# A change to a kernel

A Trainium2 kernel in raw Bass. Each change is traced through the code before it is run; then its result is given, and at the end why.

## The inputs

From the reference program:

~~~python
D_MODEL = 1024
BATCH = 1
SEQ = 256
DEPTH = 2
GRID_W = 64
CTX_LEN = 256
HEAD_DIM = 64
N_SLOTS = D_MODEL // HEAD_DIM
CONV_CH = D_MODEL // 2
CONV_W = 3
NA_HEADS = N_SLOTS // 2
NA_ROWS = 8
NA_COLS = 16
SWA_HEADS = N_SLOTS // 2
SWA_KV_HEADS = max(1, SWA_HEADS // 4)
SWA_WINDOW = 128
BLOCK = 128
DIFF_HEADS = N_SLOTS // 4
D_FF = 256 * math.ceil(8 * D_MODEL / 3 / 256)
N_EXPERTS = 8
TOP_K = 2
D_FF_EXPERT = D_FF // 2
ROPE_THETA = 10000.0
EPS = 1e-6
NEG = -1e30
N_EVEN = (DEPTH + 1) // 2
N_ODD = DEPTH // 2
NA_W = NA_HEADS * HEAD_DIM
EV_Q = 3 * CONV_CH + NA_W
EV_KV = 2 * NA_W
EV_OUT = CONV_CH + NA_W
C_Q = SWA_HEADS * HEAD_DIM
C_KV = SWA_KV_HEADS * HEAD_DIM
D_QK = DIFF_HEADS * 2 * HEAD_DIM
D_V = DIFF_HEADS * 2 * HEAD_DIM
OD_Q = C_Q + D_QK
OD_KV = 2 * C_KV + D_QK + D_V
OD_OUT = C_Q + D_V
NORM_EPS = 1e-6
D_FF_2 = 2816
CONV_CH_2 = 1024
CONV_WIDTH = 31
SSM_D_INNER = 1024
SSM_HEAD_DIM = 64
SSM_HEADS = SSM_D_INNER // SSM_HEAD_DIM
SSM_GROUPS = 2
def setup_inputs(seed=0):
    out = dict(first_inputs(seed))
    for name, value in second_inputs(seed + 1).items():
        if name != "x":
            out[name + "_2"] = value
    return out
def setup_inputs(seed=0):
    import zlib
    import numpy as np
    out = dict(_drawn_inputs(seed))
    spreads = {}
    factors = {'ev_q_g': 8.0,
     'ev_k_g': 8.0,
     'ev_rpb': 8.0,
     'od_cq_g': 8.0,
     'od_ck_g': 8.0,
     'od_sink': 8.0,
     'od_dq_g': 6.592,
     'od_dk_g': 3.808,
     'od_lam_q1': 2.892,
     'od_lam_k2': 4.086,
     'od_subln_g': 3.364,
     'conv_dw_b_2': 2.708,
     'conv_ln_b_2': 5.211,
     'ssm_conv_b_2': 3.173}
    for name, (base, spread) in spreads.items():
        noise = np.random.default_rng([zlib.crc32(name.encode()), seed]).standard_normal(out[name].shape)
        drawn = base * np.exp(spread * noise) if base else spread * noise
        out[name] = jnp.asarray(drawn.astype(out[name].dtype))
    for name, factor in factors.items():
        out[name] = (out[name] * factor).astype(out[name].dtype)
    return out
~~~

## The kernel

This version passes the check below. Parts that the changes do not touch are left out, as marked.

~~~python
from contextlib import ExitStack
import concourse.bass as bass
from concourse import mybir
import numpy as np
F32 = mybir.dt.float32
F32R = mybir.dt.float32r
ACT = mybir.ActivationFunctionType
ALU = mybir.AluOpType
AX = mybir.AxisListType
P = 128
TOK = 256
NT = TOK // P
D = 1024
KD = D // P
N = 512
# ... lines 16 to 21 left out
EXPERTS = 8
# ... lines 23 to 29 left out
        self.turn = None
        self.per = 0
    def at(self, ahead=0):
# ... lines 33 to 51 left out
        self.eng, self.sem, self.plan, self.key, self.n = eng, sem, plan, key, 0
    def put(self, ins, name=None):
        ins.then_inc(self.sem, 1)
        self.n += 1
        for each in name if isinstance(name, tuple) else (name,):
            if each:
                self.plan["new"][each] = (self.key, self.n)
        return ins
    def link(self, ins, name=None):
        self.put(ins, name)
        self.eng.wait_ge(self.sem, self.n)
def constants():
    i = np.arange(P)
    ident = np.eye(P)
    upto = (i[:, None] <= i[None, :]) * 1.0
    after = (i[:, None] > i[None, :]) * 1.0
# ... lines 68 to 73 left out
    before = np.broadcast_to((e[None, :] < e[:, None]).reshape(1, -1) * 1.0, (P, EXPERTS * EXPERTS))
    iota = np.broadcast_to(np.arange(TOK + 1) * 1.0, (P, TOK + 1))
    base = np.concatenate([ident, upto, after, lat, ctx, before, pick, iota], 1)
    tok = np.arange(TOK).reshape(NT, P).T
# ... lines 78 to 97 left out
def program(nc, a, out, plan):
# ... lines 99 to 102 left out
    def sem(name):
        if name not in sems:
            sems[name] = ctx.enter_context(nc.semaphore(name))
        return sems[name]
# ... lines 107 to 114 left out
    xhi = sb("xhi", [P, KD, TOK], F32R)
    xlo = sb("xlo", [P, KD, TOK], F32R)
    tmp = sb("tmp", [P, NT, D])
    gates = sb("gates", [P, 2, D])
# ... lines 119 to 122 left out
    ident, upto, after = kb[:, 0:P], kb[:, P:2 * P], kb[:, 2 * P:3 * P]
    pick_lat, pick_ctx = kb[:, 3 * P:4 * P], kb[:, 4 * P:5 * P]
    before = kb[:, 5 * P:5 * P + 64]
# ... lines 126 to 132 left out
    ss = sb("ss", [P, 96])
# ... lines 134 to 165 left out
    R_O = region("o", pl=([P, NT, OW], F32), pc=([P, NT, OW - OQ], F32), sq=([P, NT, QK], F32),
                 gain=([P, 4, HD], F32), qT=([P, 8, TOK], F32), kT=([P, 6, 2 * TOK], F32),
# ... lines 168 to 175 left out
    R_M = region("m", hhi=([P, FT, TOK], F32R), hlo=([P, FT, TOK], F32R), xmhi=([P, NT, D], F32R),
# ... lines 177 to 185 left out
    psum = [ctx.enter_context(nc.psum_tensor(f"bank{i}", [P, N], F32)) for i in range(8)]
    G, U, O, T = psum[0:2], psum[2:4], psum[4:6], psum[6:8]
# ... lines 188 to 209 left out
    gain_b2 = lambda l, s: cols[:, 0, 32 + 48 * l + 8 * s:40 + 48 * l + 8 * s]
# ... lines 211 to 226 left out
        def after(self, name):
            if not plan["dry"]:
                key, n = old[name]
                self.eng.wait_ge(sem(f"{key}_done"), n)
# ... lines 231 to 233 left out
    class Split:
# ... lines 235 to 261 left out
                    self.eng.wait_ge(sem("w_used"), twice(self.r, j - 3))
# ... lines 263 to 267 left out
        def step(self, between=None, urgent=False):
            ahead = self.until is None or self.r.n < self.until
            if ahead and not urgent:
                self.half(0)
            self.used.n += 1
            if between:
                self.eng.wait_ge(sem("w_used"), twice(self.used, 0))
                between()
            if ahead and urgent:
                self.half(0)
            if ahead:
                self.half(1)
                self.r.n += 1
            if self.beside:
                self.beside(self.steps)
                self.steps += 1
        def last(self, work):
            self.used.n += 1
            work(lambda: self.eng.wait_ge(sem("w_used"), twice(self.used, 0)))
# ... lines 287 to 289 left out
        def late(self, j):
            self.half(j)
            if j == 1:
                self.r.n += 1
# ... lines 294 to 299 left out
    class Use:
# ... lines 301 to 306 left out
        def tile_by_tile(self, xh, xl, k0, kt, n, banks, start, stop, mark=None):
            cut = 1 if kt == 2 else 2
            for t, bank in enumerate(banks):
# ... lines 310 to 312 left out
                tok = slice(t * P, t * P + P)
# ... lines 314 to 324 left out
                        ins.then_inc(sem("w_used"), 1)
# ... lines 326 to 328 left out
        def unit(self, xh, xl, k0, kt, n, banks, start, stop):
# ... lines 330 to 332 left out
            for j, (b0, b1) in enumerate(((0, cut), (cut, kt))):
# ... lines 334 to 338 left out
                for t, bank in enumerate(banks):
# ... lines 340 to 342 left out
                    for k in range(b0, b1):
                        tok = slice(t * P, t * P + P)
                        xk_h, xk_l = xh[:, k0 + k, tok], xl[:, k0 + k, tok] if xl is not None else None
                        wk = k - b0
                        first = start and k == 0
                        last = stop and k == kt - 1
                        nc.tensor.matmul(bank[:, 0:n], xk_h, whi[s][:, wk, 0:n], start=first, stop=False)
                        ins = nc.tensor.matmul(bank[:, 0:n], xk_h, wlo[s][:, wk, 0:n], start=False,
                                               stop=last and xl is None)
                        if xl is not None:
                            ins = nc.tensor.matmul(bank[:, 0:n], xk_l, whi[s][:, wk, 0:n], start=False,
# ... lines 354 to 364 stand in the diff
                            self.eng.wait_ge(sem("w_lo"), twice(self.r, 2 * u + j + 1))
                        for k in range(2 * j, 2 * j + 2):
                            w_h, w_l = whi[s][:, k - 2 * j, 0:n], wlo[s][:, k - 2 * j, 0:n]
                            nc.tensor.matmul(banks[t][:, 0:n], xh[:, k, tok], w_h, start=k == 0, stop=False)
                            nc.tensor.matmul(banks[t][:, 0:n], xh[:, k, tok], w_l, start=False, stop=False)
                            ins = nc.tensor.matmul(banks[t][:, 0:n], xl[:, k, tok], w_h, start=False, stop=k == 3)
                        if t == NT - 1:
                            ins.then_inc(sem("w_used"), 1)
                if t == 0:
                    ins.then_inc(sem("tile_out"), 1)
                    self.tiles_out += 1
            self.r.n += 2
# ... lines 377 to 415 left out
        for at, src in enumerate(units):
# ... lines 417 to 432 left out
    class FfnPe(Ffn):
# ... lines 434 to 456 left out
        def down(self, f, by_tile=False, also=None):
            ws = widths(f)
            last_tile = (len(ws) - 1) * 4
            for c, banks in enumerate((O, U)):
# ... lines 461 to 463 left out
                last = len(down_spans(f, c)) - 1
# ... lines 465 to 468 left out
                        self.s.tile_by_tile(hhi, hlo, k0, kt, N, banks, False, True, "tile_out")
# ... lines 470 to 476 left out
    class FfnAct(Ffn):
# ... lines 478 to 490 left out
        def pair(self, n, former, tile, roots=None):
            def silu():
# ... lines 493 to 495 left out
                for t in range(NT):
                    ins = nc.scalar.activation(sg[:, t, 0:n], G[t][:, 0:n], ACT.Silu,
                                               scale=row_root(t) if self.raw else 1.0)
# ... lines 499 to 504 left out
        def down(self, f, post=None):
            ws = widths(f)
            last = len(spans(f // P)) - 1
# ... lines 508 to 515 left out
    class FfnDve(Ffn):
# ... lines 517 to 545 left out
        def down(self, f, post=None):
            ws = widths(f)
            last = len(spans(f // P)) - 1
            for c, banks in enumerate((O, U)):
                def half_of_y():
                    if post:
                        post(c, banks).then_inc(sem("y_done"), 1)
# ... lines 553 to 556 left out
                for n, _ in enumerate(spans(f // P)):
                    if post and c and n == last:
                        def both():
                            done_()
                            self.eng.sem_inc(sem("y_done"), 1)
# ... lines 562 to 572 left out
    def dense(side, post=None, roots=None):
# ... lines 574 to 590 left out
    class Engine:
        def __init__(self, eng, key):
            self.eng, self.key = eng, key
            self.chain = Chain(eng, sem(f"{key}_done"), plan, key)
            self.put, self.link = self.chain.put, self.chain.link
            self.outs = Count()
        def after(self, *names):
            for name in names:
                if plan["dry"]:
                    continue
                key, n = old[name]
                self.eng.wait_ge(sem(f"{key}_done"), n)
# ... lines 603 to 612 left out
    def project_pe(e, s, xs, cols_, tag, extra=None, order=None, by_tile=False):
        for i, (c, n) in enumerate(blocks(cols_, order)):
            if e.outs.n >= 3:
                e.eng.wait_ge(sem("out_done"), e.outs.n - 2)
            total = sum(k for _, _, k in xs)
            done = 0
# ... lines 619 to 622 left out
                        s.tile_by_tile(xh, xl, k0, 4, n, banks, done == 0, True, "tile_out")
# ... lines 624 to 629 left out
    def project_act(e, s, k, cols_, to, extra=None, post=None, order=None, scale=None, roots=None, held=False):
        narrow_units(s, k, cols_, order)
        for i, (c, n) in enumerate(blocks(cols_, order)):
            banks = (G, U, O)[e.outs.n % 3]
            def take():
                if post:
                    post(c // N, banks)
                    e.eng.sem_inc(sem("out_done"), 1)
                    return
                if roots and i == 0:
                    roots()
                for t in range(NT):
                    ins = nc.scalar.activation(to(t, c, n), banks[t][:, 0:n], ACT.Copy,
                                               scale=scale(t) if scale else 1.0)
                ins.then_inc(sem("out_done"), 1)
            for u in range(k // P // 4):
                if post and c + N >= cols_ and u == k // P // 4 - 1:
                    s.last(lambda done: post(1, banks, done))
                    e.eng.sem_inc(sem("out_done"), 1)
                    continue
                final = held and u == k // P // 4 - 1 and i == len(blocks(cols_, order)) - 1
                if final and s.until is None:
                    s.open_step()
                    continue
                s.step(take if u == k // P // 4 - 1 and not final else None)
            e.outs.n += 1
            if extra:
                extra(i)
        return lambda t: nc.scalar.activation(to(t, c, n), banks[t][:, 0:n], ACT.Copy, scale=scale(t) if scale else 1.0)
    def project_dve(e, s, k, cols_, extra=None, post=None, order=None, opened=False):
        narrow_units(s, k, cols_, order)
        for i, (c, n) in enumerate(blocks(cols_, order)):
            banks = (G, U, O)[e.outs.n % 3]
            for u in range(k // P // 4):
                if post and c + N >= cols_ and u == k // P // 4 - 1:
                    s.last(lambda done: post(1, banks, done))
                    continue
                if opened and u == k // P // 4 - 1 and i == len(blocks(cols_, order)) - 1:
                    s.open_step()
                    continue
                s.step((lambda: post(c // N, banks)) if post and u == k // P // 4 - 1 else None)
            e.outs.n += 1
            if extra:
                extra(i)
# ... lines 674 to 701 left out
        pairs = [G, U, O]
# ... lines 703 to 705 left out
        banks = norm_banks(e, norm_kind(tag))
# ... lines 707 to 726 left out
    def norm_dve(e, src, tag, to=None, between=None):
        hi, lo = to or (xhi, xlo)
# ... lines 729 to 732 left out
        for b in range(4):
# ... lines 734 to 737 left out
            e.put(nc.vector.tensor_tensor(lo[:, sl, :].rearrange(flat), xf[:, sl, :].rearrange(flat),
                                          hi[:, sl, :].bitcast(F32).rearrange(flat), ALU.subtract),
                  (f"{tag}:x{b}", tag + ":x"))
    def norm_pe(e, tag, *deps):
        banks = norm_banks(e, norm_kind(tag))
        e.after(*deps)
        for t in range(NT):
            e.after(f"{tag}:xn{t}")
            for b in range(4):
                for k in range(2):
                    c = k * TOK + t * P
                    kk = 2 * b + k
                    ins = nc.tensor.transpose(banks[b][:, c:c + P], tmp[:, t, kk * P:kk * P + P], ident)
# ... lines 751 to 772 stand in the diff
            if not posted:
                turn(1, 1)
            e.after(f"{tag}:x01")
        s.needs[(0, 0)] = lambda: e.after(f"{tag}:x00")
# ... lines 777 to 785 stand in the diff
                                           ACT.Copy, scale=gain_(4 * half + k)), f"{tag}:hi{t}{half}")
        def squares(t):
            e.after(f"{of}:h{t}1")
            e.put(nc.scalar.activation(tmp[:, t, :], h[:, t, :], ACT.Square, scale=D ** -0.5, accum_out=row_root(t)),
                  f"{tag}:ss{t}")
        high(0, 0)
        if posted:
            high(0, 1)
            s.late(0)
        high(1, 0)
        if not posted:
            high(0, 1)
        if posted:
            s.late(1)
        squares(0)
        high(1, 1)
        squares(1)
    def raw_dve(e, s, tag, of, gain_, posted):
        banks = turn_banks(e, tag, posted)
        def low(t, half):
            e.after(f"{tag}:hi{t}{half}")
            for k in range(4):
                kk, tok = 4 * half + k, slice(t * P, t * P + P)
                e.put(nc.vector.scalar_tensor_tensor(out=xlo[:, kk, tok], in0=banks[t][half][:, k * P:k * P + P],
                                                     scalar=gain_(kk), in1=xhi[:, kk, tok].bitcast(F32),
                                                     op0=ALU.mult, op1=ALU.subtract), (f"{tag}:x{t}{half}", f"{tag}:x"))
        if not posted:
            moe_resid_dve(e, 0, 0)
            moe_resid_dve(e, 0, 1)
            low(0, 0)
            moe_resid_dve(e, 1, 0)
# ... lines 817 to 822 stand in the diff
        if posted:
            resid2_dve(e, of, 1, 1)
            s.late(0)
        low(1, 0)
        low(0, 1)
        if posted:
            s.late(1)
        low(1, 1)
    def raw_pool(e, tag):
        for t in range(NT):
            e.after(f"{tag}:ss{t}")
            e.link(nc.gpsimd.tensor_scalar(row_root(t), row_root(t), EPS, None, ALU.add))
            e.link(nc.gpsimd.tensor_tensor(row_root(t), row_root(t), mhalf[:, 0:1], ALU.pow), f"{tag}:root{t}")
    def follow(e, s, tag, pairs=4):
# ... lines 837 to 881 left out
        at = 0
# ... lines 883 to 914 left out
        part = 2 + 3 * g
# ... lines 916 to 930 left out
    def resid_half_dve(e, hh, tag, outs, c):
        e.after(tag + ":gate")
        e.eng.wait_ge(sem("out_done"), outs + c + 1)
# ... lines 934 to 936 left out
        for t in range(NT):
            e.eng.wait_ge(e.chain.sem, e.chain.n - 1)
            e.put(nc.vector.tensor_tensor(hh[:, t, rng], hh[:, t, rng], y[:, t, rng], ALU.add),
                  (f"{tag}:h{t}{c}",) + ((f"{tag}:h{t}", tag + ":h") if c else ()))
        e.eng.wait_ge(e.chain.sem, e.chain.n)
    def resid_scale_dve(e, tag, outs, c):
        e.after(tag + ":gate")
        e.eng.wait_ge(sem("out_done"), outs + c + 1)
# ... lines 945 to 947 left out
    def resid_add_dve(e, hh, tag, t):
        e.eng.wait_ge(e.chain.sem, e.chain.n)
# ... lines 950 to 953 left out
    def resid_dve(e, hh, tag, outs=None, banks=GATES):
        e.after(tag + ":gate")
        if outs is not None:
            e.eng.wait_ge(sem("out_done"), outs)
        else:
            e.link(nc.vector.tensor_copy(seed[:, 1:2], seed[:, 0:1]))
        for t in range(NT):
# ... lines 961 to 963 left out
            e.eng.wait_ge(e.chain.sem, e.chain.n)
# ... lines 965 to 1011 left out
    def late(l, st, chunk_, turn_=None):
        chunks, turn_at = LATE[l, st]
        def extra(i):
            for c in chunks.get(i, ()):
                chunk_(c)
            if turn_ and i == turn_at:
                turn_()
        return extra
# ... lines 1020 to 1026 left out
        for g, part in enumerate((2, 5)):
            side_load(e, gates[4:5, g, :], a["ada_b"][l:l + 1, part * D:part * D + D], f"late{l}")
    def mod_chunk_pe(e, s):
        if e.outs.n >= 3:
            e.eng.wait_ge(sem("out_done"), e.outs.n - 2)
        bank = (G, U, O)[e.outs.n % 3][0]
# ... lines 1033 to 1043 left out
    def mod_pe(e, s):
        e.after("spad")
        for n, c in enumerate(EARLY):
# ... lines 1047 to 1049 left out
            if n == 1:
                e.eng.wait_ge(sem("out_done"), 2)
# ... lines 1052 to 1056 left out
    def last_early_pe(e):
        e.eng.wait_ge(sem("out_done"), 4)
        e.put(column_products(EARLY_COLS[1], mr, EARLY[2:4]), "mod0:cols1")
        e.after("in_e0:x1")
    def late_pe(e, s, l, st):
        def turn_():
            e.eng.wait_ge(sem("out_done"), e.outs.n - 1)
# ... lines 1064 to 1066 left out
    def mod_chunk_act(e, s, c):
        bank = (G, U, O)[e.outs.n % 3][0]
        part, c0 = c // 2, c * N % D
# ... lines 1070 to 1072 left out
        def take():
            nc.scalar.activation(to, bank[0:4, :], ACT.Copy).then_inc(sem("out_done"), 1)
# ... lines 1075 to 1085 left out
    def first_norm_act(e, half):
        banks = norm_banks(e, "first")
        scale, shift = modulated(0, 0, 0)
# ... lines 1089 to 1097 left out
    def mod_columns_dve(e, i, gain, cols_, name, bank=None):
# ... lines 1099 to 1127 left out
    def cut_pair(e, name, b, of=None):
        of = xf if of is None else of
# ... lines 1130 to 1133 left out
    class Early:
# ... lines 1135 to 1137 left out
        def squares_act(self, e, t):
            e.put(nc.scalar.activation(self.rows(t), self.of[:, t, :], ACT.Square, scale=D ** -0.5,
                                       accum_out=row_root(t)), f"{self.tag}:ss{t}")
# ... lines 1141 to 1156 left out
            e.eng.wait_ge(sem("w_used"), twice(s.used, 0))
# ... lines 1158 to 1171 left out
        bank, n, adds = SC[i % 2], it["n"], it["adds"]
        ins = nc.tensor.matmul(bank[:, 0:n], it["q"], it["k"], start=True, stop=not adds)
# ... lines 1174 to 1191 left out
    def attn_pe(e, base, items, ready, *deps, turn=None, aside=None, tb=None, begun=False):
        e.after(*deps)
        last = len(items)
# ... lines 1195 to 1201 left out
        def outputs(i):
            e.eng.wait_ge(sem("probT_done"), tb + i + 1)
            if begun and i == 0:
                e.eng.wait_ge(sem("out_done"), e.outs.n)
# ... lines 1206 to 1241 left out
    def attn_act(e, base, items, also=None, tb=None, values=None, used=None):
        tb = base if tb is None else tb
        for i, it in enumerate(items):
# ... lines 1245 to 1247 left out
            if values and i == 2:
                e.eng.wait_ge(sem("w_used"), twice(used, 0))
                values(1).then_inc(sem("out_done"), 1)
# ... lines 1251 to 1255 left out
            nc.scalar.activation(prob[i % 2][:, 0:it["n"]], SC[i % 2][:, 0:it["n"]], ACT.Exp,
                                 bias=negm[:, i:i + 1], accum_out=den[:, i:i + 1]).then_inc(sem("exp_done"), 1)
# ... lines 1258 to 1264 left out
    def odd_attn_pe(e, s, base, items):
        last, place = len(items), odd_places(items)
# ... lines 1267 to 1286 left out
        for i in range(last):
            if i + 2 < last:
                scores(i + 2)
            if i == 0:
                e.eng.wait_ge(sem("out_done"), e.outs.n)
# ... lines 1292 to 1406 left out
        both = p_e[:, st, t, 1536:2560].rearrange("p (a h d) -> p a h d", a=2, d=HD)
# ... lines 1408 to 1424 left out
    def even_ctx_dve(e, i, outs):
        if i < NT:
            if i == 0:
                e.eng.wait_ge(sem("out_done"), outs)
# ... lines 1429 to 1444 left out
    def even_lat_act(e, i, outs):
# ... lines 1446 to 1451 left out
        if i in (6, 7):
            if i == 6:
                e.eng.wait_ge(sem("out_done"), outs + 3)
            even_squares_act(e, 0, i - 6)
    def even_ctx_act(e, i, outs):
        if i == 4:
            even_q_out(e, 0, T)
        if i == 6:
            e.eng.wait_ge(sem("out_done"), outs + 3)
# ... lines 1461 to 1477 left out
    def even_ctx_pe(e, i):
# ... lines 1479 to 1491 left out
        if i == 4:
            e.after("convT0", "qk_e:1")
            e.put(turn_pairs(T, rows_(1), 2048), "kT_ps1")
            e.eng.wait_ge(sem("out_done"), e.outs.n - 1)
# ... lines 1496 to 1566 left out
    pl, pc, sq, gain, qTo, kTo, band, rope, unit_, gcos, gsin, gcol = (
# ... lines 1568 to 1576 left out
    def odd_out_pe(e, s, last_turn, last_out):
        follow(e, s, "cat_o")
        def between():
            e.after("cat_o:x1")
            last_turn()
# ... lines 1582 to 1594 left out
    def odd_out_act(e, s):
        def take():
            for t in range(NT):
                ins = nc.scalar.activation(y[:, t, 0:N], OUT_BANKS[0][t][:, :], ACT.Copy)
            ins.then_inc(sem("out_done"), 2)
# ... lines 1600 to 1604 left out
    def odd_resid_dve(e, s):
        e.outs.n += 2
        def work(done):
            e.after("res_o:gate")
            e.eng.wait_ge(sem("out_done"), e.outs.n)
            for t in range(NT):
                e.put(nc.vector.tensor_tensor(y[:, t, 0:N], y[:, t, 0:N], U[0][:, :], ALU.mult))
            e.eng.wait_ge(e.chain.sem, e.chain.n)
# ... lines 1613 to 1664 left out
        e.link(nc.vector.scalar_tensor_tensor(out=c, in0=c, scalar=lame[:, 0:1], in1=den[:, n - 1:n],
                                              op0=ALU.mult, op1=ALU.mult))
        own, other = rows4[(i - 1) % 4], rows4[i % 4]
        e.put(nc.vector.scalar_tensor_tensor(out=other, in0=other, scalar=c, in1=own,
                                             op0=ALU.mult, op1=ALU.add), f"merged{i}")
# ... lines 1670 to 1703 left out
    def odd_products_dve(e, t, parts):
# ... lines 1705 to 1714 left out
        e.eng.wait_ge(e.chain.sem, e.chain.n)
    def odd_keys_pool(e):
        quad = lambda ap: ap.rearrange("p (h a b c) -> p h a b c", a=2, b=2, c=16)
        e.after("lat keys out", "q_turned")
        for t in range(NT):
# ... lines 1720 to 1728 left out
            e.eng.wait_ge(e.chain.sem, e.chain.n)
# ... lines 1730 to 1734 left out
            e.eng.wait_ge(e.chain.sem, e.chain.n)
    def odd_turn_dve(e, t, hd, n):
        at = hd % 16 * HD
# ... lines 1738 to 1740 left out
        part = by_head(src[:, t, hd * HD:(hd + n) * HD])
# ... lines 1742 to 1747 left out
    def odd_q_act(e, i, outs):
# ... lines 1749 to 1753 left out
        if i == 4:
            e.eng.wait_ge(sem("out_done"), outs + 2)
            for t in range(NT):
                e.put(nc.scalar.activation(sq[:, t, 0:OQ], pl[:, t, 0:OQ], ACT.Square), f"sq_q{t}")
    def odd_q_dve(e, s, i, outs):
# ... lines 1759 to 1763 left out
        if i == 4:
            e.after("odd tables")
            e.eng.wait_ge(sem("out_done"), outs + 2)
# ... lines 1767 to 1775 left out
    def odd_k_act(e, i, outs):
        if i == 0:
            plan["new"]["lat keys out"] = ("out", outs)
            e.eng.wait_ge(sem("out_done"), outs)
# ... lines 1780 to 1789 left out
        if i == 3:
            e.eng.wait_ge(sem("out_done"), outs + 2)
# ... lines 1792 to 1850 left out
        pairs = [G, U, O]
        pairs.pop(last % 3)
        return pairs
    def odd_twins_pe(e):
        twins, _ = key_banks(e.outs.n)
        e.eng.wait_ge(sem("out_done"), e.outs.n)
# ... lines 1857 to 1928 left out
    def odd_also_act(e, s, i):
        if i == 2:
            e.eng.wait_ge(sem("w_used"), twice(s.used, 0))
            odd_values_act(e, e.outs.n - 1, 1).then_inc(sem("out_done"), 1)
# ... lines 1933 to 1979 left out
        own, at = diff_other[half][:, t * 2 * P:t * 2 * P + 2 * P], 4 * half + 2 * t
# ... lines 1981 to 2010 left out
    mhi, mlo, xmhi, xmlo, ohi, olo, sel, selT, mask, kept, turn, order, slot_of, weight, share, ids = R_M.values()
# ... lines 2012 to 2028 left out
    def moe_norm_act(e):
        rms_act(e, h, "moe", "res_o:h")
        for t in range(NT):
            e.after(f"moe:xT{t}0")
            for k in range(4):
                to, bank = moe_x(t, k)
                scale, shift = moe_scale(k)
                e.put(nc.scalar.activation(to, bank, ACT.Identity, bias=shift, scale=scale), f"moe:xf{t}{k}")
    def moe_norm_dve(e):
# ... lines 2038 to 2040 left out
        for t in range(NT):
            e.after(f"moe:xT{t}1")
            for k in range(4, KD):
                to, bank = moe_x(t, k)
                scale, shift = moe_scale(k)
# ... lines 2046 to 2060 left out
        at = lambda i: O[i // 2][:, 64 + 8 * i:72 + 8 * i]
# ... lines 2062 to 2099 left out
        e.link(nc.vector.scalar_tensor_tensor(out=kept[:, 0, :], in0=O[0][:, 64:72], scalar=float(EXPERTS),
                                              in1=kept[:, 1, :], op0=ALU.mult, op1=ALU.add))
# ... lines 2102 to 2158 left out
        banks = G
# ... lines 2160 to 2170 left out
        for banks, rows in ((G, xmhi), (T, xmlo)):
# ... lines 2172 to 2181 left out
        for banks, x_ in ((G, xhi), (T, xlo)):
# ... lines 2183 to 2198 left out
    def scatter_pe(e, i):
        w = wide(i)
        e.after(f"selT{i}")
        for c in range(2):
            for t in range(NT):
                bank = sum_banks(i)[c][t]
                for j in range(w):
                    for part in (ohi, olo):
                        first = j == 0 and part is ohi and i == DENSE
                        last = j == w - 1 and part is olo and i == EXPERTS - 1
# ... lines 2209 to 2320 left out
    def experts_dve(e, f):
# ... lines 2322 to 2332 left out
        for i in range(EXPERTS):
# ... lines 2334 to 2371 left out
            s.step(lambda: out_lo(0, O))
            s.step()
            s.step()
            s.step(lambda: out_lo(1, U), urgent=i == EXPERTS - 1)
            f.ys.n += 2
    def moe_resid_dve(e, c, t):
        part = slice(c * N, c * N + N)
        e.after(f"scattered{EXPERTS - 1}:{c}")
        e.link(nc.vector.tensor_tensor(y[:, t, part], y[:, t, part], sum_banks(EXPERTS - 1)[c][t][:, :], ALU.add))
        e.after(f"res_m:gate{c}")
# ... lines 2382 to 2392 stand in the diff
                e.eng.wait_ge(sem("tile_out"), s.tiles_out)
                sums(0, c, banks)
                done()
                sums(1, c, banks)
                return
            sums(0, c, banks)
            e.after(f"{tag}:y{c}")
            sums(1, c, banks)
        return post
    def post_dve(e, tag, i):
        def scaled(t, c, banks):
            return nc.vector.tensor_tensor(y[:, t, c * N:c * N + N], banks[t][:, :], gates[:, i % 2, c * N:c * N + N],
                                           ALU.mult)
        def post(c, banks, done=None):
            if done:
                e.after(f"{tag}:sum01")
                e.link(scaled(0, c, banks))
                resid2_dve(e, tag, 0, 0)
                resid2_dve(e, tag, 0, 1)
                e.after(f"{tag}:sum11")
                e.link(scaled(1, c, banks))
                done()
                resid2_dve(e, tag, 1, 0)
                return None
            e.after(f"{tag}:gain")
            e.put(scaled(1, c, banks), f"{tag}:y{c}")
            e.after(f"{tag}:sum0{c}")
            return scaled(0, c, banks)
        return post
    def resid2_dve(e, tag, t, half):
        if half == 0:
            e.after(f"{tag}:root{t}")
        part = slice(half * N, half * N + N)
        e.link(nc.vector.scalar_tensor_tensor(out=h[:, t, part], in0=y[:, t, part], scalar=ss[:, t:t + 1],
                                              in1=h[:, t, part], op0=ALU.mult, op1=ALU.add),
               (f"{tag}:h{t}{half}", tag + ":h"))
    def resid2_pool(e, tag, i, l, s_, dep, factor):
        if dep:
            e.after(dep)
        row = gates[:, i % 2, :]
# ... lines 2433 to 2442 stand in the diff
            e.link(nc.gpsimd.tensor_tensor(s_, s_, mhalf[:, 0:1], ALU.pow), f"{tag}:root{t}")
    def ffn2_weights(l, f):
        w = a["ffn_w1_2"][l, f]
        return w[:, 0:FF], w[:, FF:2 * FF], a["ffn_w2_2"][l, f]
    p_h, hpad, hid, xhead, headhi, headlo, mu, rstd = (
# ... lines 2448 to 2473 left out
        k, at = (PE_TILES[1], i) if i < 8 else (PE_TILES[0], i - 9)
        return [(k, j) for j in range(TAPS_A_STEP * at, TAPS_A_STEP * at + TAPS_A_STEP) if 0 <= j < TAPS]
    def early_conv_act(e, i, outs):
        if i in (4, 5):
            e.eng.wait_ge(sem("out_done"), outs + 2)
# ... lines 2479 to 2514 left out
    def xbc_pe(e):
        e.eng.wait_ge(sem("out_done"), e.outs.n)
# ... lines 2517 to 2531 left out
    def head_pe(e):
        e.after("head hi", "head lo")
        for t in range(NT):
            for k in range(KD):
                tok = slice(t * P, t * P + P)
# ... lines 2537 to 2544 left out
    def conv_taps_dve(e):
        for group in DVE_TILES:
            e.after(f"hpad{group[-1] // 2}")
            for j in range(TAPS):
                for k in group:
# ... lines 2550 to 2553 left out
                    else:
                        e.eng.wait_ge(e.chain.sem, e.chain.n - len(group) + 1)
# ... lines 2556 to 2559 left out
    def early_conv_dve(e, i, outs, taps):
        if i in (6, 8):
# ... lines 2562 to 2564 left out
            e.eng.wait_ge(sem("out_done"), outs + 3 + half)
# ... lines 2566 to 2593 left out
        for half in range(2):
# ... lines 2595 to 2626 left out
        for half in range(2):
# ... lines 2628 to 2663 left out
    def early_ssm_act(e):
        e.after("dt abs")
        e.link(nc.scalar.activation(ABS, ABS, ACT.Exp, scale=-1.0))
        e.link(nc.scalar.activation(ABS, ABS, ACT.Ln, bias=onec[:, 0:1]))
        e.link(nc.scalar.activation(srow2[:, 1, :], srow2[:, 1, :], ACT.Exp), "a exp")
        e.eng.wait_ge(sem("out_done"), e.outs.n)
# ... lines 2670 to 2708 left out
        for part, c in BY_HALF:
# ... lines 2710 to 2712 left out
        banks = (G, U, O)[(e.outs.n + c) % 3]
# ... lines 2714 to 2724 left out
    def hyb_out_act(e, s, post):
        s.step()
        first, second = ((G, U, O)[(e.outs.n + c) % 3] for c in range(2))
        def take():
            post(0, first)
            e.eng.sem_inc(sem("out_done"), 1)
# ... lines 2731 to 2734 left out
        e.eng.sem_inc(sem("out_done"), 1)
# ... lines 2736 to 2744 left out
    def ssm_pe(e, s):
# ... lines 2746 to 2754 left out
        for c in range(NT):
            for g in range(2):
                tok = slice(c * P, c * P + P)
# ... lines 2758 to 2810 left out
        e.link(nc.vector.scalar_tensor_tensor(out=DT.rearrange("p t h -> p (t h)"), in0=DT.rearrange("p t h -> p (t h)"),
                                              scalar=0.0, in1=ABS.rearrange("p t h -> p (t h)"),
                                              op0=ALU.max, op1=ALU.add))
        e.link(nc.vector.tensor_scalar(srow2[:, 1, :], srow2[:, 1, :], -1.0, None, ALU.mult))
        e.link(nc.vector.tensor_tensor(ADT, DT, a_step(srow2[:, 1, :]), ALU.mult), "adt")
    def conv4_dve(e, rows_):
        e.after("gpad")
        for j in range(4):
            for b in rows_:
# ... lines 2820 to 2823 left out
                else:
                    e.eng.wait_ge(e.chain.sem, e.chain.n - len(rows_) + 1)
# ... lines 2826 to 2892 left out
        part = lambda ap: ap[:, 0:4, t * P:t * P + P]
# ... lines 2894 to 2903 left out
    def dil_also_act(e, s, i):
        if i == DIL_HI:
            s.late(1)
        if i == 30:
            merge_act(e, 0)
        if i == A_TURN + 2:
            dil_turn_act(e, 0, PT[(A_TURN - 1) % 2])
    def dil_out_pe(e, s):
        def ready(t):
# ... lines 2913 to 2919 stand in the diff
    odd_rows = [gates[:, 1, :], hc[:, 1, :], p_a[:, 0, 0:D]]
    def dilated_query(b, odd):
        return odd_rows[b // 4][:, b % 4 * TOK:b % 4 * TOK + TOK] if odd else qTa[:, b, :]
    def dilated_items():
        items = []
# ... lines 2925 to 2948 left out
    def dil_act(e, i):
# ... lines 2950 to 2958 left out
        if i % 2 == 0 and 4 <= i < 4 + 2 * 6:
# ... lines 2960 to 2965 left out
            for b in range(2):
# ... lines 2967 to 2971 left out
                e.put(nc.scalar.activation(odd_rows[r][HD:P, 2 * b * TOK:2 * b * TOK + 2 * TOK], T[b][HD:P, :], ACT.Copy,
                                           scale=HD ** -0.5), f"dilqk{r}")
    def dil_pe(e, i):
        if 1 <= i <= 6:
            r = i - 1
            e.eng.wait_ge(sem("out_done"), e.outs.n - 1)
# ... lines 2978 to 3006 left out
    def merge_low_dve(e, base, t):
        e.eng.wait_ge(sem("exp_done"), base + 24 * (t + 1))
        e.eng.wait_ge(sem("max_done"), base + 24 * (t + 1))
        low = ss[:, t * 8:t * 8 + 8]
# ... lines 3011 to 3025 left out
        part = raw_out(t * 3 + g)
# ... lines 3027 to 3038 left out
        for half in range(2):
# ... lines 3040 to 3084 left out
        FF0.banks = (G, U, O)[(e.outs.n + 2) % 3]
# ... lines 3086 to 3096 left out
        FF0.banks = (G, U, O)[(outs + 2) % 3]
# ... lines 3098 to 3138 left out
    with ctx:
# ... lines 3140 to 3160 left out
                    sp.wait_ge(sem("dve_done"), n)
# ... lines 3162 to 3184 left out
                    sp.wait_ge(sem("dve_done"), n)
# ... lines 3186 to 3229 left out
        def _(act):
# ... lines 3231 to 3234 left out
            for name in ("silu_done", "turned_hi"):
                act.sem_inc(sem(name), 1)
# ... lines 3237 to 3244 left out
            for st in range(2):
# ... lines 3246 to 3254 left out
                if st:
                    act.sem_inc(sem("out_done"), 1)
# ... lines 3257 to 3261 left out
                if st:
                    act.sem_inc(sem("out_done"), 2)
# ... lines 3264 to 3269 left out
            if on(3):
                act.sem_inc(sem("out_done"), 2)
# ... lines 3272 to 3288 left out
            if on(5):
# ... lines 3290 to 3300 left out
                norm_act(e, y, "ssm", lambda k: cols[:, 1, 96 + k:97 + k], None, "ssm:h", between=s.step)
                hyb_out_act(e, s, post_act(e, s, "rh"))
            if on(6):
                for tag, l, g_, of, posted in (("a1", 0, 4, "rh", "proj"), ("b0", 1, 0, "ra1", "ffn")):
                    raw_act(e, s, tag, of, lambda k: gain_b2(l, g_)[:, k:k + 1], posted)
                    dense(f, post_act(e, s, "r" + tag), roots(tag))
                raw_act(e, s, "in_at", "rb0", lambda k: gain_b2(1, 2)[:, k:k + 1], "ffn")
                s.with_(lambda i: dil_act(e, i))
                values = project_act(e, s, D, QKV, lambda t, c, n: p_a[:, t, c:c + n], scale=row_root,
                                     roots=roots("in_at"), held=True)
                s.with_(None)
# ... lines 3312 to 3319 stand in the diff
            e = Engine(dve, "dve")
            s = Split(dve, False)
            f = FfnDve(dve, s)
            setup_dve(e)
            for name in ("product_ready", "turned_lo", "y_done"):
                dve.sem_inc(sem(name), 1)
# ... lines 3326 to 3387 left out
            if on(5):
# ... lines 3389 to 3399 left out
                hyb_out_dve(e, s, post_dve(e, "rh", 1))
            if on(6):
                for i, (tag, l, g_, of, posted) in enumerate((("a1", 0, 4, "rh", "proj"), ("b0", 1, 0, "ra1", "ffn"))):
                    raw_dve(e, s, tag, of, lambda k: gain_b2(l, g_)[:, k:k + 1], posted)
                    dense(f, post_dve(e, "r" + tag, 2 + i), roots(tag))
                raw_dve(e, s, "in_at", "rb0", lambda k: gain_b2(1, 2)[:, k:k + 1], "ffn")
                project_dve(e, s, D, QKV, opened=True)
                every, raw_take = dil_every(e, s, ATT0[4])
# ... lines 3408 to 3417 stand in the diff
        def _(pe):
            e = Engine(pe, "pe")
            s = Use(pe)
            f = FfnPe(pe, s)
            pe.sem_inc(sem("turned"), 1)
            setup_pe(e)
# ... lines 3424 to 3444 left out
            for st in range(2):
                e.eng.wait_ge(sem("out_done"), e.outs.n - (0 if st else 1))
# ... lines 3447 to 3457 left out
            if on(2):
                e.eng.wait_ge(sem("out_done"), e.outs.n)
# ... lines 3460 to 3493 left out
            if on(6):
                for tag, of, posted in (("a1", "rh", "proj"), ("b0", "ra1", "ffn")):
                    raw_pe(e, s, tag, of, posted)
                    dense(f)
                raw_pe(e, s, "in_at", "rb0", "ffn")
                def also(i):
                    dil_pe(e, i)
                    if i == QKV // N - 2:
                        s.needs[6] = lambda: s.between_tiles(lambda: attn_first_pe(
                            e, A_ITEMS, None, "dilqk2", "dilqk5", "masks", "qa last zeros"))
                project_pe(e, s, [(xhi, xlo, KD)], QKV, "in_at", also)
                e.eng.wait_ge(sem("out_done"), e.outs.n - 1)
                attn_pe(e, ATT0[4], A_ITEMS, lambda e, i: e.after(f"raw{i // 8 - 2}") if i % 8 == 0 and i >= 16
                        else None, "dilqk2", "dilqk5", "masks", "qa last zeros",
# ... lines 3508 to 3514 stand in the diff
    from concourse.bass_utils import run_bass_kernel_spmd as run
    arrays = {k: np.ascontiguousarray(v) for k, v in inputs.items()}
    arrays.update(constants())
    rows, width = TOK // 64, 64
    r, c = np.arange(rows), np.arange(width)
# ... lines 3520 to 3537 left out
~~~

## The check

Each version is built for the chip and then run in the instruction-level simulator with its race detector on. The run must end, and the outputs must be finite and agree with the reference within bounds. A version can fail by a data race, a semaphore race, a deadlock, NaN or inf, wrong values, a read of memory that it has not written, or a refusal by the build. The simulator fills memory that was never written with NaN and refuses most reads of bytes that still belong to an earlier tile.

## Change 1, to the kernel above

~~~diff
--- before.py
+++ after.py
@@ -354,11 +354,13 @@
                                                    stop=last)
                 ins.then_inc(sem("w_used"), 1)
             self.r.n += 1
-        def tiles_apart(self, xh, xl, n, pairs, ready):
+        def tiles_apart(self, xh, xl, n, pairs, ready, between):
             for t in range(NT):
                 ready(t)
                 tok = slice(t * P, t * P + P)
                 for u, banks in enumerate(pairs):
+                    if t and u:
+                        between()
                     for j in range(2):
                         s = (2 * (self.r.n + u) + j) % 4
                         if t == 0:
@@ -751,22 +753,27 @@
                 if t == NT - 1:
                     e.put(ins, f"{tag}:xT{b}")
     def turn_banks(e, tag, posted):
-        taken = {None: (), "ffn": (1,), "proj": ((e.outs.n - 1) % 3,)}[posted]
+        taken = {None: (), "ffn": (1,)}.get(posted, ((e.outs.n - 1) % 3,))
         first = e.outs.n % 3 if tag[:3] == "in_" else 0
         pair = next(i for i in (2, 0, 1) if i not in taken and i != first)
         return (G, U, O)[pair], T
+    def raw_turn_pe(e, tag, of, banks, t, half):
+        e.after(f"{of}:h{t}{half}")
+        for k in range(4):
+            ins = nc.tensor.transpose(banks[t][half][:, k * P:k * P + P],
+                                      h[:, t, (4 * half + k) * P:(4 * half + k) * P + P], ident)
+        e.put(ins, f"{tag}:xT{t}{half}")
     def raw_pe(e, s, tag, of, posted):
         banks = turn_banks(e, tag, posted)
+        assert tag != "b1" or banks == (O, T)
         def turn(t, half):
-            e.after(f"{of}:h{t}{half}")
-            for k in range(4):
-                ins = nc.tensor.transpose(banks[t][half][:, k * P:k * P + P],
-                                          h[:, t, (4 * half + k) * P:(4 * half + k) * P + P], ident)
-            e.put(ins, f"{tag}:xT{t}{half}")
-        ahead = ((0, 0), (0, 1), (1, 0)) if posted else ((0, 0), (1, 0))
+            raw_turn_pe(e, tag, of, banks, t, half)
+        ahead = {None: ((0, 0), (1, 0)), "apart": ()}.get(posted, ((0, 0), (0, 1), (1, 0)))
         for t, half in ahead:
             turn(t, half)
         def second_tile():
+            if posted == "apart":
+                turn(1, 0)
             turn(*((1, 1) if posted else (0, 1)))
             e.after(f"{tag}:x10")
         def second_half():
@@ -777,9 +784,23 @@
         s.needs[(1, 0)] = second_tile
         s.needs[(0, 4)] = second_half
         s.needs[(1, 4)] = lambda: e.after(f"{tag}:x11")
+    def raw_high_act(e, tag, banks, gains, t, half):
+        e.after(f"{tag}:xT{t}{half}")
+        for k in range(4 * half, 4 * half + 4):
+            e.put(nc.scalar.activation(xhi[:, k, t * P:t * P + P], banks[t][half][:, k % 4 * P:k % 4 * P + P],
+                                       ACT.Copy, scale=gains[:, k:k + 1]), f"{tag}:hi{t}{half}")
+    def raw_low_dve(e, tag, banks, gains, t, half):
+        e.after(f"{tag}:hi{t}{half}")
+        for k in range(4 * half, 4 * half + 4):
+            tok = slice(t * P, t * P + P)
+            e.put(nc.vector.scalar_tensor_tensor(out=xlo[:, k, tok], in0=banks[t][half][:, k % 4 * P:k % 4 * P + P],
+                                                 scalar=gains[:, k:k + 1], in1=xhi[:, k, tok].bitcast(F32),
+                                                 op0=ALU.mult, op1=ALU.subtract), (f"{tag}:x{t}{half}", f"{tag}:x"))
     def raw_act(e, s, tag, of, gain_, posted):
         banks = turn_banks(e, tag, posted)
         def high(t, half):
+            if posted == "apart" and t == 0:
+                return
             e.after(f"{tag}:xT{t}{half}")
             for k in range(4):
                 e.put(nc.scalar.activation(xhi[:, 4 * half + k, t * P:t * P + P], banks[t][half][:, k * P:k * P + P],
@@ -817,6 +838,12 @@
             low(1, 0)
             moe_resid_dve(e, 1, 1)
             low(0, 1)
+            low(1, 1)
+            return
+        if posted == "apart":
+            low(1, 0)
+            s.late(0)
+            s.late(1)
             low(1, 1)
             return
         low(0, 0)
@@ -2382,11 +2409,52 @@
         e.link(nc.vector.tensor_tensor(y[:, t, part], y[:, t, part], MOE_GATES[c][:, :], ALU.mult))
         e.link(nc.vector.tensor_tensor(h[:, t, part], h[:, t, part], y[:, t, part], ALU.add),
                (f"res_m:h{t}{c}", "res_m:h"))
+    def sums_act(e, tag, t, c, banks):
+        at = 84 + 2 * t + c
+        e.link(nc.scalar.activation(tmp[:, t, 0:N], banks[t][:, :], ACT.Square, scale=D ** -0.5,
+                                    accum_out=ss[:, at:at + 1]), f"{tag}:sum{t}{c}")
+    def rat_act(e, s):
+        pairs = [(G, U, O)[(e.outs.n + c) % 3] for c in range(2)]
+        s.tiles_out += 1
+        e.eng.wait_ge(sem("tile_out"), s.tiles_out)
+        for c in range(2):
+            sums_act(e, "rat", 0, c, pairs[c])
+        s.step()
+        for half in range(2):
+            raw_high_act(e, "b1", (O, T), gain_b2(1, 4), 0, half)
+        def second_tile(done):
+            done()
+            for c in range(2):
+                sums_act(e, "rat", 1, c, pairs[c])
+        s.last(second_tile)
+        e.eng.sem_inc(sem("out_done"), 2)
+        e.outs.n += 2
+    def rat_dve(e, s):
+        pairs = [(G, U, O)[(e.outs.n + c) % 3] for c in range(2)]
+        def scaled(t, c):
+            part = slice(c * N, c * N + N)
+            e.link(nc.vector.tensor_tensor(y[:, t, part], pairs[c][t][:, :], gates[:, 0, part], ALU.mult))
+        e.eng.wait_ge(e.chain.sem, e.chain.n)
+        e.after("rat:gain", "rat:sum01")
+        for c in range(2):
+            scaled(0, c)
+        for half in range(2):
+            resid2_dve(e, "rat", 0, half)
+        s.step()
+        for half in range(2):
+            raw_low_dve(e, "b1", (O, T), gain_b2(1, 4), 0, half)
+        def second_tile(done):
+            done()
+            for c in range(2):
+                e.after(f"rat:sum1{c}")
+                scaled(1, c)
+            for half in range(2):
+                resid2_dve(e, "rat", 1, half)
+        s.last(second_tile)
+        e.outs.n += 2
     def post_act(e, s, tag):
         def sums(t, c, banks):
-            at = 84 + 2 * t + c
-            e.link(nc.scalar.activation(tmp[:, t, 0:N], banks[t][:, :], ACT.Square, scale=D ** -0.5,
-                                        accum_out=ss[:, at:at + 1]), f"{tag}:sum{t}{c}")
+            sums_act(e, tag, t, c, banks)
         def post(c, banks, done=None):
             if done:
                 s.tiles_out += 1
@@ -2433,10 +2501,15 @@
         side_load(e, row, a["norm_g_2"][l, s_:s_ + 1, :].broadcast_to([P, D]), f"post{i % 2}")
         loaded(e, f"post{i % 2}", i // 2 + 1)
         e.link(nc.gpsimd.tensor_scalar(row, row, factor, None, ALU.mult), f"{tag}:gain")
-        for t in range(NT):
+        def eps(t):
             e.after(f"{tag}:sum{t}0")
             e.link(nc.gpsimd.tensor_scalar(ss[:, 84 + 2 * t:85 + 2 * t], ss[:, 84 + 2 * t:85 + 2 * t], EPS, None, ALU.add))
+        eps(0)
+        if tag != "rat":
+            eps(1)
         for t in range(NT):
+            if t and tag == "rat":
+                eps(1)
             e.after(f"{tag}:sum{t}1")
             s_ = ss[:, t:t + 1]
             e.link(nc.gpsimd.tensor_tensor(s_, ss[:, 84 + 2 * t:85 + 2 * t], ss[:, 85 + 2 * t:86 + 2 * t], ALU.add))
@@ -2913,7 +2986,10 @@
             if t:
                 dil_turn_pe(e, 1, psum[6])
             e.after(f"cat_a:x{t}")
-        s.tiles_apart(xhi, xlo, N, [(G, U, O)[(e.outs.n + c) % 3] for c in range(2)], ready)
+        def first_tile():
+            raw_turn_pe(e, "b1", "rat", (O, T), 0, 0)
+            raw_turn_pe(e, "b1", "rat", (O, T), 0, 1)
+        s.tiles_apart(xhi, xlo, N, [(G, U, O)[(e.outs.n + c) % 3] for c in range(2)], ready, first_tile)
         e.outs.n += 2
     p_a, qTa, kTa, dist, dil, slope, one = (R_A[n] for n in ("p", "qT", "kT", "dist", "dil", "slope", "one"))
     stage_d = flat3(y[:, :, :])
@@ -3312,8 +3388,8 @@
                 attn_act(e, ATT0[4], A_ITEMS, lambda i: dil_also_act(e, s, i), tb=TURNED4, values=values, used=s.used)
                 merge_act(e, 1)
                 dil_turn_act(e, 1, psum[6])
-                project_act(e, s, D // 2, D, None, post=post_act(e, s, "rat"))
-                raw_act(e, s, "b1", "rat", lambda k: gain_b2(1, 4)[:, k:k + 1], "proj")
+                rat_act(e, s)
+                raw_act(e, s, "b1", "rat", lambda k: gain_b2(1, 4)[:, k:k + 1], "apart")
                 dense(f, post_act(e, s, "rb1"), roots("b1"))
         @block.vector
         def _(dve):
@@ -3408,10 +3484,8 @@
                 attn_dve(e, ATT0[4], A_ITEMS, every=every, tb=TURNED4)
                 merge_dve(e, ATT0[4])
                 dil_cut_dve(e, 1)
-                rat = post_dve(e, "rat", 4)
-                project_dve(e, s, D // 2, D, post=lambda c, banks, done=None: rat(c, banks, done) if done
-                            else e.link(rat(c, banks)))
-                raw_dve(e, s, "b1", "rat", lambda k: gain_b2(1, 4)[:, k:k + 1], "proj")
+                rat_dve(e, s)
+                raw_dve(e, s, "b1", "rat", lambda k: gain_b2(1, 4)[:, k:k + 1], "apart")
                 dense(f, post_dve(e, "rb1", 5), roots("b1"))
                 resid2_dve(e, "rb1", 1, 1)
         @block.tensor
@@ -3508,7 +3582,7 @@
                         turn=lambda e, i: dil_before_turn_pe(e, i), aside=lambda e, i: dil_aside_pe(e, i),
                         tb=TURNED4, begun=True)
                 dil_out_pe(e, s)
-                raw_pe(e, s, "b1", "rat", "proj")
+                raw_pe(e, s, "b1", "rat", "apart")
                 dense(f)
 def kernel(**inputs):
     import concourse.bacc as bacc
~~~

### Trace

**Step 1, the hunks.**
- `tiles_apart` gains `between()`, called at t=1, u=1, between the two pairs of tile 1. It touches PE order, `w_used` and `tile_out`.
- `turn_banks` accepts "apart". `raw_turn_pe` is split out; an assert pins b1 to `(O, T)`; the ahead set is empty and `second_tile` turns (1,0) and (1,1).
- `raw_high_act` and `raw_low_dve` are new: banks O[0] and O[1], writing `xhi` and `xlo`, tile 0.
- `raw_act` and `raw_dve` skip tile 0 under "apart".
- `sums_act` is hoisted; `rat_act` and `rat_dve` are new: `ss` 84..87, `tmp`, `y`, `h`, `tile_out`, `out_done`.
- `resid2_pool` delays `eps(1)` for rat.
- `dil_out_pe` passes `first_tile`, and the three callers switch over.

**Step 2, tile_out.** On PE, `if t == 0: ins.then_inc(sem("tile_out"), 1)` sits in the t loop after both pairs, so it fires once, after pair 0 and pair 1 of tile 0. ACT does `s.tiles_out += 1` and waits for that count. The old path counted one in `post(..., done)` too, so the counters still match. Matmuls complete in program order, so both tile 0 banks are complete at that value.

**Step 3, can ACT wait for tile_out before its step?** Tile 0 on PE needs both units, U0 and U1, in split form. Were U1 not split before `s.step()`, this would deadlock. In the passing code the first block's step waited `twice(self.used, 0)` before `half(1)`, and `w_used` is incremented only in tile 1. With U1 half 1 unsplit, PE could never reach tile 1. So U1 was already split and the step splits U2. The call order before this point is unchanged, so the new early wait can be met.

**Step 4, weight slots.** There are four half slots, and U0 and U1 fill all of them. U2 half 0 waits for U0 half 0, and U2 half 1 for U0 half 1. PE increments both in tile 1, u=0, ahead of `between()`. PE enters tile 1 after `cat_a:x1`, from `dil_turn_act` and `dil_cut_dve`, both earlier than the new code on ACT and DVE. The step completes without `between()` having run. The two later `late` calls split U3 after `last` has seen U1 used. Two units in all are split, as before.

**Step 5, the cycle through the residual.** PE in `between()` waits `rat:h00`, then `rat:h01`. DVE makes them before its step, from `rat:sum01`, `rat:gain` and `rat:root0`.
- ACT makes sum00 and sum01 before its step.
- Pool runs `eps(0)` after sum00, waits sum01, and puts root0. Under the old order `eps(1)` would wait for sum10, which ACT issues only after xT00 and U1, a cycle. `if tag != "rat"` breaks it.
- ACT waits xT00 and xT01 (PE, in `between`), then puts hi00 and hi01; DVE waits these for x00 and x01.
- PE goes on to U1 tile 1, both engines pass `done()`, then sum10 and sum11, eps(1), root1, h10, h11.

No edge points backwards.

**Step 6, PE after the projection.** `raw_pe` has nothing ahead. `needs[(0, 0)]` waits x00, put in `rat_dve`. `second_tile` turns (1,0) and (1,1) after h10 and h11, then waits x10. ACT runs `s.late(0)` and then `high(1, 0)`; DVE runs `low(1, 0)` before both of its lates. `late(0)` needs only U1's slots on the printed condition. The staging release is left out; ACT is one half in front of DVE here. `second_half` waits x01, put in `rat_dve`. x11 follows from `low(1, 1)`. The old `resid2_dve(e, of, 1, 1)` is skipped by the return, and `rat_dve` has already put h11 in its loop over halves.

**Step 7, does the transpose land on a live bank?** Tile 0 turns into O[0] and O[1] while pair 0's tile 1 result is unread. With n the count before `dil_out_pe`, the pairs are n%3 and n+1. n%3=0 gives G and U, leaving O clear. n%3=1 gives U and O; then (n+1)%3 is 2, `turn_banks` would choose another pair, and the assert would refuse. n%3=2 gives O then G: the assert holds, yet O[1] would be overwritten and values would be wrong. The count comes from left-out lines, so this remains open. Nine QKV blocks, if QKV is 4608, leave n equal mod 3 to the count before them, also unseen.

**Step 8, bank sharing, taking G and U.** ACT sums tile 0 in G[0] and U[0]; DVE reads them only after sum01. PE is then on G[1]. DVE reads G[1] after sum10 while ACT reads U[1], then U[1] after sum11. For O, ACT reads O[0] after xT00 while PE writes O[1]; DVE reads O[0] after hi00, the last of four puts. The PSUM page of the Trainium skill makes any two engines on one bank and quadrant an error; none meet here. T[0] is psum[6], used by `dil_turn`: PE's turn(1,0) waits h10, which lies behind `dil_turn_act` and `dil_cut_dve`. Dense writing G and U comes after x00, which follows DVE's reads of tile 0; tile 1's are behind h10 and h11.

**Step 9, xhi and xlo.** `tiles_apart` still reads `xhi[:, k, tok]` for tile 1 while the new code writes columns 0:128, tile 0. Are the sets disjoint? `xhi[:, k, t * P:t * P + P]` with t=0 is, and tile 0's reads precede xT00 on PE. Tile 1 columns are written after xT10, later than U1.

**Step 10, y, ss and tmp now touched earlier.** `stage_d` is y. DVE writes `y[:, 0]` after sum01, which ACT issues after `dil_turn_act(e, 1, ...)`, itself behind ACT's reads of the stage. Merge uses `ss` from column 0; Pool writes columns 0 and 1 after sum01, again behind the merge. `tmp[:, 0, 0:N]` is now written possibly while DVE runs `dil_cut_dve(e, 1)`; before, ACT waited for `w_used` first. The body of that cut is left out; its visible `part` picks k 0:4 of a tile, the shape of xhi and xlo. Open, but slight.

**Step 11, same-engine order and counts.** The VectorE page warns that same-engine read-after-write needs a semaphore: `scaled` and `resid2_dve` use `link`, and `rat_dve` opens with `wait_ge(e.chain.sem, e.chain.n)`. The sums are linked, so tmp is written serially. Pool eps and adds are linked. `out_done` gets 2 as before, with `outs.n += 2` on all three engines. `.get(None, ...)` still yields `()`. The operands are legal: ACT and DVE read PSUM with one PSUM tensor each, and Pool touches SBUF only.

**Step 12, weighing.** No cycle and no unordered access appears in the printed lines. The riskiest new access is the transpose into O[0] and O[1] inside the projection. It is closed against stale sharing by `e.after(f"{of}:h{t}{half}")` and the assert, save for the unseen case n%3=2. Next is the earlier write of `tmp`. The forecast is a pass.

Verdict before the run: it passes the check (chance of passing: 80 in 100).

### Result

The version passed the check.

## Why change 1 passed

A near version failed with a data race:

~~~text
PsumBankConflict: PSUM bank conflict (core 0): Activation READ(bank1) and the earlier DVE READ(bank1) both use PSUM bank 1, partitions 0-31, and nothing orders them: the earlier instruction is DVE instruction #2201 and engine Activation is only synchronized with DVE instructions through #2190.
Prior Instruction I-10680 : DVE TensorTensor wait:S[w_used]>=892 out=[dt.float32@y_set+1024:[[2048, 128], [1, 512]]] in=[dt.float32@bank1_set:[[512, 128], [1, 512]], dt.float32@gates_set:[[2048, 128], [1, 512]]] op=AluOpType.mult  update:S[dve_done]++1
[cut]
~~~

From that version to this one:

~~~diff
--- before.py
+++ after.py
@@ -2447,4 +2447,5 @@
             done()
             for c in range(2):
+                e.after(f"rat:sum1{c}")
                 scaled(1, c)
             for half in range(2):
~~~

The place that could most easily have broken is tile 1 of the projection, where ACT squares each PSUM result and DVE scales the same result. In `second_tile`, both engines pass `done()` on the same `w_used` value, so that wait puts them in no order towards each other. The order comes from `e.after(f"rat:sum1{c}")` before `scaled(1, c)`: DVE reads a bank only after ACT's linked `sums_act` on it has finished. While DVE reads the first bank, ACT may read only the other one.

The near version lacks exactly that line. Its message names the DVE multiply waiting `w_used>=892`, with bank1 and `gates` as inputs and `y_set+1024` as output: that is `scaled(1, 0)`, with `pairs[0][1]` = G[1]. The other side is an Activation read of bank1, likely the Square of `sums_act(e, "rat", 1, 0, ...)`; the message cuts off its record. DVE #2201 lies past #2190, up to which Activation was synchronized.

The deciding rule is in the message and in the Trainium skill's PSUM page: two engines on one bank and quadrant must be ordered, two reads included. Tile 0 has the same protection from `e.after("rat:gain", "rat:sum01")`, because sum00 is linked before sum01.

On a chip. No chip run of this version is shown, and a pass in the simulator leaves that open.

The trace in hindsight. Step 8 decided it, with "DVE reads G[1] after sum10 while ACT reads U[1]"; this is the line the near version lacks. Step 7 left the pair order open on unprinted counts. Bank1 written to tile 1, column block 0 of `y` fixes `pairs[0]` as G in the near version, and the differing line alters no count, so O is free for the turns. Step 10 left `tmp` against the omitted body of `dil_cut_dve` open; the pass shows no race reported there, but not the body itself. Steps 4 and 6 leaned on the left-out bodies of `half` and the staging code; the run ended without deadlock.

To carry over. When a change makes ACT and DVE both read one PSUM bank after the same matmul wait, check for a further wait that orders the two reads, for each tile and each bank.
